# A change to a kernel

A Trainium2 kernel in raw Bass. Each change is traced through the code before it is run; then its result is given, and at the end why.

## The inputs

From the reference program:

~~~python
D_MODEL = 1024
BATCH = 1
SEQ = 256
DEPTH = 2
DEC_BATCH = 8
DEC_SEQ = 1
PAST_LEN = 2048
PAGE_SIZE = 128
N_MIXERS = 2
N_LRU_LAYERS = (DEPTH + 1) // 2
N_MLSTM_LAYERS = DEPTH // 2
CONV_W = 4
D_RNN = D_MODEL
LRU_BLOCKS = 16
LRU_BW = D_RNN // LRU_BLOCKS
LRU_C = 8.0
M_INNER = 2 * D_MODEL
M_HEADS = 4
M_HD = M_INNER // M_HEADS
QKV_BS = 4
M_CHUNK = 64
N_KEYS = 128
N_EXPERTS = N_KEYS * N_KEYS
P_HEADS = 8
P_DKEY = 256
P_HALF = P_DKEY // 2
P_TOPK = 16
PEER_BLOCK = 256
EPS = 1e-6
kernel_name = 'hybrid_rglru_mlstm_peer_adaln_step'
~~~

The reference program's inputs, by name, type and shape:

~~~text
x_prompt: float32 [1, 256, 1024]
x_sample: float32 [8, 1, 1024]
c_prompt: float32 [1, 1024]
c_sample: float32 [8, 1024]
state_lru_h: float32 [1, 8, 1024]
state_lru_conv: float32 [1, 8, 3, 1024]
state_mlstm_C: float32 [1, 8, 4, 512, 512]
state_mlstm_n: float32 [1, 8, 4, 512]
state_mlstm_m: float32 [1, 8, 4]
state_mlstm_conv: float32 [1, 8, 3, 2048]
w_ada: float32 [2, 1024, 6144]
b_ada: float32 [2, 6144]
norm_mix: float32 [2, 1024]
norm_ffn: float32 [2, 1024]
norm_f: float32 [1024]
lru_w_in: float32 [1, 1024, 2048]
lru_conv_w: float32 [1, 4, 1024]
lru_conv_b: float32 [1, 1024]
lru_w_a: float32 [1, 16, 64, 64]
lru_b_a: float32 [1, 1024]
lru_w_i: float32 [1, 16, 64, 64]
lru_b_i: float32 [1, 1024]
lru_lambda: float32 [1, 1024]
lru_w_out: float32 [1, 1024, 1024]
ml_w_in: float32 [1, 1024, 4096]
ml_conv_w: float32 [1, 4, 2048]
ml_conv_b: float32 [1, 2048]
ml_w_q: float32 [1, 512, 4, 4]
ml_w_k: float32 [1, 512, 4, 4]
ml_w_v: float32 [1, 512, 4, 4]
ml_w_ig: float32 [1, 6144, 4]
ml_b_ig: float32 [1, 4]
ml_w_fg: float32 [1, 6144, 4]
ml_b_fg: float32 [1, 4]
ml_skip: float32 [1, 2048]
ml_ln_g: float32 [1, 2048]
ml_w_out: float32 [1, 2048, 1024]
peer_w_q: float32 [2, 1024, 2048]
peer_keys: float32 [2, 8, 2, 128, 128]
peer_u: float32 [2, 16384, 1024]
peer_v: float32 [2, 16384, 1024]
~~~

## The kernel

This version passes the check below. Parts that the changes do not touch are left out, as marked.

~~~python
from contextlib import ExitStack
import concourse.bass as bass
from concourse import mybir
ALU = mybir.AluOpType
ACT = mybir.ActivationFunctionType
F32 = mybir.dt.float32
F32R = mybir.dt.float32r
U32 = mybir.dt.uint32
AX_X = mybir.AxisListType.X
P = 128
TILE = 1024
SLOTS = 8
HALVES = 4
PAIRS = SLOTS // 2
# ... lines 15 to 21 left out
def column_layout(D, D_RNN, M_INNER):
    at, out = 0, {}
# ... lines 24 to 32 left out
def tile_plan(D, D_RNN, M_INNER, DEPTH, N_KEYS):
    kd, kr, km = D // P, D_RNN // P, M_INNER // P
    at, first = 0, {}
# ... lines 36 to 39 left out
        first[name] = at
        at += n
    return first, at
def half_plan(D, D_RNN, M_INNER, N_KEYS):
    kd, kr, km = D // P, D_RNN // P, M_INNER // P
    at, first = 0, {}
# ... lines 46 to 48 left out
        first[name] = at
# ... lines 50 to 52 left out
def decoder_step(nc, stream, cols_d, consts_d, c_d, x_d, lru_h_d, lru_conv_d, ml_conv_d, ml_n_d, gates_d, C_d,
# ... lines 54 to 56 left out
    NSMP = lru_conv_d.shape[3]
    NPR = TOK - NSMP
    KM = ml_conv_d.shape[1]
    D, M_INNER = NC * P, KM * P
    HEADS = 4
    HC = KM // HEADS
    MHD = M_INNER // HEADS
    NSEQ = NSMP + 1
    KEYS = P
# ... lines 66 to 68 left out
    FIRST, NTILES = tile_plan(D, D, M_INNER, 2, KEYS)
    HALF = half_plan(D, D, M_INNER, KEYS)
# ... lines 71 to 73 left out
    with ExitStack() as ctx:
        def sb(name, shape, dt=F32):
            return ctx.enter_context(nc.sbuf_tensor(name, shape, dt))
        def sem(name):
            return ctx.enter_context(nc.semaphore(name))
# ... lines 79 to 104 left out
        w_hi, w_lo = w_parts[:, 0], w_parts[:, 1]
        g_hi, g_lo = g_parts[:, 0], g_parts[:, 1]
        ps = ctx.enter_context(nc.psum_tensor("ps", [P, 8, BANK], F32))
# ... lines 108 to 117 left out
        def scr(at, *shape):
            n = 1
            for s in shape:
                n *= s
            assert at + n <= 6144
            v = SCR[:, at:at + n]
            names = "abcd"[:len(shape)]
            if len(shape) == 1:
                return v
            return v.rearrange(f"p ({' '.join(names)}) -> p {' '.join(names)}", **dict(zip(names[1:], shape[1:])))
        def col(name, i=0, n=1):
            return cols[:, COL[name][0] + i:COL[name][0] + i + n]
# ... lines 130 to 132 left out
        scale = scr(512, NC, NSEQ)
# ... lines 134 to 143 left out
        MT = KM * TOK
        xm = big(0, KM, 3 + NPR)
        xms = big(KM * (3 + NPR), KM, 4, NSMP)
        MB = KM * (3 + NPR) + KM * 4 * NSMP
        xc, qT, kT, vT = (big(MB + i * MT, KM, TOK) for i in range(4))
        hT = vT
# ... lines 150 to 152 left out
        Cbuf = [big(MB + (1 + i // 4) * MT + i % 4 * 2 * MHD, 2, MHD) for i in range(8)]
        CBUFS = len(Cbuf)
        UNITS = 2 * NSMP * HEADS
        RB = VB + 4 * M_INNER
        assert RB == V_AT
        Cq = big(RB, MHD)
        v_raw = hT.rearrange("p c t -> p (c t)")
        GB = RB + M_INNER
# ... lines 161 to 173 left out
        qn = big(GB, KM, NSMP)
        qs = big(GB + 128, KM, NSMP)
        one_col = big(GB + 256, 2 * HEADS * NSMP - 1)
        em = big(0, HEADS, NPR)
# ... lines 178 to 185 stand in the diff
        mu_s = big(MT + KM * NSMP, HEADS, NSMP)
        std_s = big(MT + KM * NSMP + HEADS * NSMP, HEADS, NSMP)
        exp_f, zero, Frow, t_a, t_b, t_c = (scr(i * TOK, TOK) for i in range(6))
        G = big(0, KEYS, TOK)
# ... lines 190 to 202 left out
        ssum = scr(1944, NB, PH)
        EXP_ROWS, FREE_ROW = (40, 72, (TB + 16 * TOK + 2 * 2048) // TOK // 8 * 8), TC // TOK // 8 * 8
        picks = scr(0, NB, 3, PICKS)
        pickT = scr(1152, 3, TOK)
        minus_w = scr(0, TOK)
        OH = 4
        BY_ACT = 3
        oh_j = [scr(2048 + i * 1024, 4, KEYS) for i in range(OH)]
        oh_i = [scr(2048 + i * 1024 + 512, 4, KEYS) for i in range(OH)]
        pair_in = [sem(f"pair_in{i}") for i in range(PAIRS)]
        pairs_used = sem("pairs_used")
# ... lines 214 to 257 left out
        st_done = sem("st_done")
# ... lines 259 to 262 left out
        den_done = sem("den_done")
        num_done = sem("num_done")
        num_read = sem("num_read")
# ... lines 266 to 272 stand in the diff
        C_in = [sem(f"C_in{i}") for i in range(CBUFS)]
        C_out = [sem(f"C_out{i}") for i in range(CBUFS)]
        vb_done = sem("vb_done")
# ... lines 276 to 279 left out
        one_col_ready = sem("one_col_ready")
        qs_ready = sem("qs_ready")
        C_scaled = sem("C_scaled")
# ... lines 283 to 288 stand in the diff
        Cq_turned = sem("Cq_turned")
        hT_ready = sem("hT_ready")
        mu_done = sem("mu_done")
# ... lines 292 to 296 left out
        z_ready = sem("z_ready")
# ... lines 298 to 315 left out
        hi_ready = sem("hi_ready")
        lo_ready = [sem("lo_even_ready"), sem("lo_odd_ready")]
# ... lines 318 to 325 left out
        def u_tile_at(l, row):
            if mixed(l, row):
                k = 2 * (row - MIXED[0])
                return FIRST["u0_ada1"] + k, HALF["u0_ada1"] + 2 * k
            name, k = ("u0_end", row - MIXED[1]) if l == 0 and row >= MIXED[1] else (f"u{l}", row)
            return FIRST[name] + k, HALF[name] + 2 * k
        def half_of(n, half):
# ... lines 333 to 340 stand in the diff
        npr_ready = sem("npr_ready")
        block = ctx.enter_context(nc.Block())
        GROUPS = TOK // 4
# ... lines 344 to 346 left out
        def _(sp):
            def pair(n, slot):
                sp.dma_start(ring[:, 2 * slot:2 * slot + 2, :].rearrange("p a b -> p (a b)"),
# ... lines 350 to 363 stand in the diff
                pe.wait_ge(pair_in[(n0 + k) // 2 % PAIRS], (r + (n0 + k) // SLOTS + 1) * 16)
            def w_at(n0, k, c):
                return ring[:, (n0 + k) % SLOTS, c * P:(c + 1) * P]
            def begins(ins, n0, k):
                if (n0 + k) % 2 == 0:
                    ins.then_inc(pairs_used, 1)
            def mm(out, lhsT, rhs, start=True, stop=True, shared=False):
                return nc.tensor.matmul(out, lhsT, rhs, start=start, stop=stop, skip_group_check=shared)
            def split_chunk(out, n, j0, rounds=0, start=True, stop=True, v_row=None, norm=None):
                for half in range(2):
                    j = j0 + half
                    pe.wait_ge(lo_ready[half], rounds * SLOTS + (j // 2 + 1))
                    for i in range(4):
                        c = 4 * half + i
                        w = (w_hi[:, j % HALVES, i * P:(i + 1) * P], w_lo[:, j % HALVES, i * P:(i + 1) * P])
                        if v_row is None:
                            x_hi, x_lo = h_hi[:, c, :], h_lo[:, c, :]
                            first, end = start and c == 0, stop and c == NC - 1
                        else:
                            x_hi, x_lo = g_hi[:, v_row % 2, :], g_lo[:, v_row % 2, :]
                            out, first, end = ps[:, c, 0:TOK], start, stop
                        if norm is not None:
                            pe.wait_ge(h_ready, norm * NC + c + 1)
                        last = mm(out, w[0], x_hi, first, False)
# ... lines 388 to 411 left out
            def ada_tile(n, c, j0, rounds=0):
                for half in range(2):
                    j = j0 + half
                    pe.wait_ge(lo_ready[half], rounds * SLOTS + (j // 2 + 1))
# ... lines 416 to 436 left out
            for k in range(2 * NC):
# ... lines 438 to 441 left out
                if k > 0 and 2 * k % NC == 0:
                    part = 1 + 2 * k // NC
# ... lines 444 to 465 left out
            def peer(l):
# ... lines 467 to 489 left out
                def u_rows(r, first_row):
                    for k in range(SLOTS):
# ... lines 492 to 496 left out
                        rounds = r * 2 if mix else r
# ... lines 498 to 562 left out
            for j in range(3):
                need(n0, 2 * j)
                for c in range(KM):
# ... lines 566 to 570 left out
                    if j == 2 or c == 0:
                        first = mm(ps[:, 4 + n % 4, NPR:TOK], w, tokens(j, c, NPR, TOK))
# ... lines 573 to 612 left out
            last.then_inc(st_done, 1)
# ... lines 614 to 647 left out
            for hd in range(HEADS):
                for c in range(HC):
                    last = mm(ps[:, 7, P + hd * NSMP:P + (hd + 1) * NSMP], ones, qn[:, hd * HC + c, :],
                              c == 0, c == HC - 1)
# ... lines 652 to 656 left out
            def prompt_C(n):
                hd = n // HC
                if n >= 2:
                    pe.wait_ge(cp_copied, n - 1)
                for t in range(2):
                    mm(ps[:, 7, NPR + n:NPR + n + 1], kt[:, t, n * P:(n + 1) * P], ones[:, 0:1], t == 0, t == 1)
                for t in range(2):
                    last = mm(ps[:, 5 + n % 2, :], kt[:, t, n * P:(n + 1) * P],
                              vt[:, t, hd * MHD:(hd + 1) * MHD], t == 0, t == 1)
                last.then_inc(cp_done, 1)
            def spread_v(m):
                b, hd = m // HEADS, m % HEADS
                if m >= 2:
                    pe.wait_ge(C_new, 2 * (m - 2) + 2)
                mm(ps[:, m % 2, :], v_pick[:, b:b + 1].to_broadcast([2 * NSMP, P]),
                   v_stack[:, hd * MHD:(hd + 1) * MHD]).then_inc(vb_done, 1)
# ... lines 673 to 680 stand in the diff
                    o = ps[:, 2 + i, hd % 2 * NPR:(hd % 2 + 1) * NPR]
                    for c in range(HC):
                        last = mm(o, ones, src[:, hd * HC + c, 0:NPR], c == 0, c == HC - 1)
                last.then_inc(ready, 1)
            n0 = FIRST["ml_z"]
            spread_v(0)
            for m in range(NSMP * HEADS):
                if m + 1 < NSMP * HEADS:
                    spread_v(m + 1)
                if m < KM:
                    if m >= 2:
                        pe.wait_ge(z_ready, m - 1)
                    split_chunk(ps[:, 2 + m % 2, 0:TOK], n0 + m, HALF["ml_z"] + 2 * m)
# ... lines 694 to 697 left out
                for i in range(2):
                    if m == AT_MU + i:
                        pe.wait_ge(z_ready, KM)
                        head_sums(i, hT, mu_done)
                    if m == AT_VAR + i:
# ... lines 703 to 706 left out
            for e in range(HC):
# ... lines 708 to 710 left out
            last.then_inc(Cq_turned, 1)
            pe.wait_ge(hT_ready, 1)
            mm(ps[:, 2, 0:KM * NSMP], ones, hT[:, :, NPR:TOK]).then_inc(mu_done, 1)
# ... lines 714 to 719 stand in the diff
        @block.scalar
        def _(act):
            def flat(v):
                return v.rearrange("p c t -> p (c t)")
            def func(to, of, f, **kw_):
                return nc.scalar.activation(to, of, f, **kw_)
            def high(n, j0, rounds=0):
                act.wait_ge(pair_in[n // 2 % PAIRS], (rounds + n // SLOTS + 1) * 16)
                for half in range(2):
                    j = j0 + half
                    if j >= HALVES or not isinstance(rounds, int):
                        act.wait_ge(half_used, rounds * (2 * SLOTS) + (j - HALVES + 1))
                    func(w_hi[:, j % HALVES, :], half_of(n, half), ACT.Copy).then_inc(hi_ready, 1)
            def tile_used(j0, rounds=0):
                act.wait_ge(half_used, rounds * (2 * SLOTS) + (j0 + 2))
            act.dma_start(c_sb, c_d).then_inc(cond_in, 16)
            for to, of in ((cols[:], cols_d), (consts[:], consts_d), (x[:], x_d), (h0, lru_h_d)):
                act.dma_start(to, of).then_inc(inputs_in, 16)
# ... lines 738 to 740 left out
            func(c_parts[:, :, 0:NSEQ], c_sb, ACT.Copy).then_inc(c_hi_ready, 1)
            for t in range(NC):
                high(t, HALF["ada0"] + 2 * t)
            act.wait_ge(inputs_in, 16 * 5)
            def norm(n, stage=None):
# ... lines 746 to 754 left out
                if stage:
                    act.wait_ge(h_made, n * (NC + 1) + 1)
                    func(h_hi[:, :, NPR:TOK], h_raw[n][:, :, NPR:TOK], ACT.Copy).then_inc(h_hi_ready, 1)
# ... lines 758 to 767 left out
            func(lam8[:], col("lru_lambda", 0, NC), ACT.Abs).then_inc(lam_abs, 1)
            act.wait_ge(lam_abs, 1)
            func(lam8[:], lam8[:], ACT.Exp, scale=-1.0).then_inc(lam_exp, 1)
            norm(0, "lru_in")
            n0, j0 = FIRST["lru_in"], HALF["lru_in"]
# ... lines 773 to 782 left out
            for g, (to, bias) in enumerate(((ra, "lru_b_a"), (ig, "lru_b_i"))):
                for c in range(NC):
                    n = g * NC + c
                    act.wait_ge(lgate_done, n + 1)
                    func(to[:, c, :], ps[:, n % 6, 0:TOK], ACT.Sigmoid, bias=col(bias, c)).then_inc(lgate_act, 1)
            act.wait_ge(loga_ready, 1)
            for hf in HALVES_OF_NC:
                func(flat(ra[:, hf, :]), flat(la[:, hf, :]), ACT.Exp).then_inc(a_ready, 1)
            for i, hf in enumerate(HALVES_OF_NC):
                act.wait_ge(a_ready, i + 1)
                func(flat(la[:, hf, :]), flat(la[:, hf, :]), ACT.Tanh, scale=-1.0).then_inc(a_ready, 1)
            for i, hf in enumerate(HALVES_OF_NC):
                act.wait_ge(tt_ready, i + 1)
                func(flat(la[:, hf, :]), flat(la[:, hf, :]), ACT.Sqrt).then_inc(sqrt_ready, 1)
            def peer(l):
# ... lines 798 to 805 stand in the diff
                for k in range(2 * PH):
                    if k + 2 < 2 * PH:
                        high(n0 + k + 2, j0 + 2 * k + 4)
                    tile_used(j0 + 2 * k)
                    func(pq[:, k, :], ps[:, k % 4, 0:TOK], ACT.Copy).then_inc(pq_ready[l], 1)
                n = 0
                for b, (t0, nb) in enumerate(BLOCKS):
                    for q in range(4):
                        act.wait_ge(sc_done[l], n + 1)
                        func(flat(S[0:nb, b, 4 * q:4 * q + 4, :]), ps[0:nb, 4 + n % 4, :], ACT.Copy)\
# ... lines 816 to 824 left out
                def rows(r, first_row):
                    for row in range(first_row, first_row + SLOTS):
                        mix = mixed(l, row)
                        rounds = r * 2 if mix else r
                        for i in range(2 if mix else 1):
                            ahead = tile_of[row] + i + 2
                            if ahead < len(order):
# ... lines 832 to 838 left out
                at = 0
                for until in sorted({*EXP_ROWS, *MIXED, FREE_ROW, KEYS}):
# ... lines 841 to 846 left out
                    at = until
# ... lines 848 to 891 left out
            for k in range(KM + 2):
                if k + 2 < KM:
                    high(n0 + k + 2, j0 + 2 * k + 4)
                if k < KM:
                    tile_used(j0 + 2 * k)
                    last_tap(xc, xm, xms, k, KM, k % 4, "ml_conv_w", "ml_conv_b").then_inc(mx_copied, 1)
                if k >= 2:
                    act.wait_ge(conv_ready, k - 1)
                    func(xc[:, k - 2, :], xc[:, k - 2, :], ACT.Silu).then_inc(xc_ready, 1)
            n = 0
            for j, to in enumerate((qT, kT, vT)):
                for c in range(KM):
                    act.wait_ge(qkv_done, n + 1)
                    func(to[:, c, :], ps[:, 4 + n % 4, 0:TOK], ACT.Copy,
                         scale=float(MHD) ** -0.5 if j == 1 else 1.0).then_inc(qkv_act, 1)
# ... lines 907 to 910 left out
            func(exp_f[0:HEADS], exp_f[0:HEADS], ACT.Exp, scale=-1.0).then_inc(gate_exp, 1)
            n = 0
            for to, factor, nblocks in ((kt, float(MHD) ** -0.5, 2), (vt, 1.0, 3)):
                for b in range(nblocks):
                    nb = BLOCKS[b][1]
                    for q in range(KM // 4):
# ... lines 917 to 920 left out
                        else:
                            o = slice(q * BANK, (q + 1) * BANK)
                            func(v_stack[:, o], ps[0:2 * NSMP, n % 4, :], ACT.Copy,
                                 scale=col("v_sign")[0:2 * NSMP]).then_inc(v_signed, 1)
                            func(v_raw[0:2 * NSMP, o], ps[0:2 * NSMP, n % 4, :], ACT.Copy).then_inc(vk_copied, 1)
# ... lines 926 to 928 left out
            for i in range(2):
                last = func(flat(em[:, 2 * i:2 * i + 2, :]), ps[:, 6 + i, :], ACT.Exp, scale=-1.0)
            last.then_inc(em_ready, 1)
            act.wait_ge(rows_ready, 1)
            func(flat(srow[0:HEADS]), flat(srow[0:HEADS]), ACT.Exp).then_inc(srow_exp, 1)
# ... lines 934 to 941 left out
            n0, j0 = FIRST["ml_z"], HALF["ml_z"]
            for k in range(2):
                high(n0 + k, j0 + 2 * k)
            def scale_C(m):
                b, hd = m // HEADS, m % HEADS
                for q in range(2):
                    u = 2 * m + q
                    act.wait_ge(C_in[u % CBUFS], 16 * (u // CBUFS + 1))
                    C_u = flat(Cbuf[u % CBUFS])
                    func(C_u, C_u, ACT.Copy, scale=bc[:, hd, 0, b:b + 1]).then_inc(C_scaled, 1)
# ... lines 952 to 960 stand in the diff
                    k = m - 1
                    if k + 2 < KM:
                        high(n0 + k + 2, j0 + 2 * k + 4)
                    tile_used(j0 + 2 * k)
                    func(z[:, k, :], ps[:, 2 + k % 2, 0:TOK], ACT.Silu).then_inc(z_ready, 1)
                if m + 1 < NSMP * HEADS:
                    scale_C(m + 1)
                scale_rd(m)
# ... lines 969 to 979 stand in the diff
                        func(hsq[:, 8 * i:8 * i + 8, :], hT[:, 8 * i:8 * i + 8, 0:NPR], ACT.Square)\
                            .then_inc(hsq_ready, 1)
                    if m == AT_SQRT + i:
                        act.wait_ge(hvar_ready, i + 1)
                        func(flat(hstd[:, 2 * i:2 * i + 2]), flat(hstd[:, 2 * i:2 * i + 2]), ACT.Sqrt)\
                            .then_inc(hstd_ready, 1)
            act.wait_ge(hvar_ready, 3)
            func(flat(std_s), flat(std_s), ACT.Sqrt).then_inc(hstd_ready, 1)
            peer(1)
            norm(4)
        @block.gpsimd
        def _(pool):
            def joined(v):
# ... lines 993 to 1002 stand in the diff
                with pool.Fori(0, POOL_ROWS // SLOTS) as r:
                    for k in range(SLOTS):
                        j = j0 + 2 * k + 1
                        pool.wait_ge(hi_ready, r * (2 * SLOTS) + (j + 1))
                        nc.gpsimd.tensor_tensor(w_lo[:, j % HALVES, :], half_of(FIRST[f"u{l}"] + k, 1),
                                                w_hi[:, j % HALVES, :].bitcast(F32), ALU.subtract)\
                            .then_inc(lo_ready[1], 1)
            def differences(l):
                iota3 = iota.unsqueeze(1).to_broadcast([P, BY_ACT, KEYS])
                def build(r, s):
                    if not (isinstance(r, int) and r == 0):
                        pool.wait_ge(route_done[l], r * OH + (s + 1 - OH))
                    i3 = pickT[:, 0, bass.ds(r * (4 * OH) + 4 * s, BY_ACT)].unsqueeze(2)\
                        .to_broadcast([P, BY_ACT, KEYS])
                    nc.gpsimd.tensor_tensor(oh_i[s][:, 0:BY_ACT, :], iota3, i3, ALU.subtract)\
# ... lines 1018 to 1021 left out
                with pool.Fori(1, GROUPS // OH) as r:
# ... lines 1023 to 1034 left out
            pool.dma_start(nst, ml_n_d).then_inc(ml_inputs_in, 16)
            pool.dma_start(joined(xms[:, :, 0:3, :]), joined(ml_conv_d)).then_inc(ml_inputs_in, 16)
            pool.wait_ge(conv_ready, KM)
            pool.dma_start(ml_conv_p_o, xm[:, :, NPR:NPR + 3]).then_inc(ml_conv_stored, 16)
# ... lines 1039 to 1063 stand in the diff
            differences(1)
            pool.wait_ge(y_ready, 1)
# ... lines 1066 to 1073 stand in the diff
        def _(dve):
            count = [0]
            def link(ins):
                count[0] += 1
                ins.then_inc(dve_seq, 1)
                dve.wait_ge(dve_seq, count[0])
            vec = nc.vector
            tt, ts, stt = vec.tensor_tensor, vec.tensor_scalar, vec.scalar_tensor_tensor
            def flat(v):
                return v.rearrange("p c t -> p (c t)")
            def low(n, j0, r=0, halves=2):
                for half in range(halves):
                    j = j0 + half
                    dve.wait_ge(hi_ready, r * (2 * SLOTS) + (j + 1))
                    tt(w_lo[:, j % HALVES, :], half_of(n, half), w_hi[:, j % HALVES, :].bitcast(F32),
                       ALU.subtract).then_inc(lo_ready[half], 1)
            def tile_used(j0):
                dve.wait_ge(half_used, j0 + 2)
            def copy_part(l, j0):
                tile_used(j0)
                for half in range(2):
                    vec.tensor_copy(ada_rows[l][half][0:2 * NSEQ, :], ps[0:2 * NSEQ, 4 + half, :])\
                        .then_inc(ada_copied, 1)
            def minus_softplus(out, raw, e, z_, z2, p, scale_):
                link(ts(z_, e, 2.0, None, ALU.add))
                link(vec.reciprocal(z_, z_))
# ... lines 1100 to 1111 left out
            def norm(n, gain, l, part, stage):
# ... lines 1113 to 1118 left out
                ts(rstd, ps[:, 0, 0:TOK], 1.0 / D, EPS, ALU.mult, ALU.add).then_inc(ms_ready, 1)
                dve.wait_ge(rms_ready, n + 1)
                link(vec.reciprocal(rstd, rstd))
                hs_ = h[:, :, NPR:TOK]
                link(tt(hs_, x[:, :, NPR:TOK], rstd[:, NPR:TOK].unsqueeze(1).to_broadcast([P, NC, NSMP]), ALU.mult))
                link(tt(hs_, hs_, scale[:, :, 1:NSEQ], ALU.mult))
                tt(hs_, hs_, shift[:, :, 1:NSEQ], ALU.add).then_inc(h_made, 1)
                for c in range(NC + 2):
# ... lines 1127 to 1132 left out
                    if c >= 2:
                        dve.wait_ge(h_hi_ready, n * (NC + 1) + c)
                        stt(h_lo[:, c - 2, 0:NPR], h[:, c - 2, 0:NPR], shift[:, c - 2, 0:1],
                            h_hi[:, c - 2, 0:NPR].bitcast(F32), ALU.add, ALU.subtract).then_inc(h_ready, 1)
# ... lines 1137 to 1168 left out
            def modulation(l, first, n, seen):
                tt(mod[l][:, first:first + n, :],
                   ps[:, 7, first * NSEQ:(first + n) * NSEQ].rearrange("p (c s) -> p c s", s=NSEQ),
                   over_tokens(col(f"b_ada{l}", first, n), NSEQ), ALU.add).then_inc(mod_ready, 1)
# ... lines 1173 to 1198 left out
            for i, hf in enumerate(HALVES_OF_NC):
                dve.wait_ge(a_ready, i + 3)
                link(tt(bx[:, hf, :], ra[:, hf, :], ra[:, hf, :], ALU.mult))
                stt(la[:, hf, :], bx[:, hf, :], 1.0, la[:, hf, :], ALU.add, ALU.mult).then_inc(tt_ready, 1)
# ... lines 1203 to 1218 left out
            def peer(l):
# ... lines 1220 to 1223 left out
                def low_row():
                    row = rows[0]
                    if row < KEYS:
                        n, j = u_tile_at(l, row)
                        if row == POOL_ROWS:
                            dve.wait_ge(lo_ready[1], j // 2)
# ... lines 1230 to 1237 left out
                for b, (t0, nb) in enumerate(BLOCKS):
# ... lines 1239 to 1276 left out
                    tt(picks[0:nb, b, 2, :].rearrange("p (a k) -> p a k", a=PH), tp,
                       tp[:, :, 0:1].to_broadcast([nb, PH, TOPK]), ALU.subtract).then_inc(top_ready[l], 1)
# ... lines 1279 to 1339 left out
                def v_rows(r):
                    for k in range(SLOTS):
                        low(FIRST[f"v{l}"] + k, HALF[f"v{l}"] + 2 * k, r)
                        dve.wait_ge(g_hi_ready[l], r * SLOTS + (k + 1))
                        tt(g_lo[:, k % 2, :], BIG[:, bass.ds(r * (SLOTS * TOK) + k * TOK, TOK)],
                           g_hi[:, k % 2, :].bitcast(F32), ALU.subtract).then_inc(g_lo_ready[l], 1)
# ... lines 1346 to 1352 left out
            for k in range(1, KM + 1):
# ... lines 1354 to 1358 left out
                tap(xc, xm, xms, k - 1, KM, "ml_conv_w", 2).then_inc(conv_ready, 1)
            vec.tensor_copy(xm_twice.rearrange("p c (r b) -> p c r b", r=2),
                            xms[:, :, 3, :].unsqueeze(2).to_broadcast([P, KM, 2, NSMP])).then_inc(xm_twice_ready, 1)
            H_ = slice(0, HEADS)
            dve.wait_ge(gate_done, 1)
            vec.tensor_copy(Frow[0:2 * HEADS], ps[0:2 * HEADS, 4, 0:TOK]).then_inc(gate_rows, 1)
            ts(irow[H_], ps[H_, 4, 0:TOK], col("ml_b_ig")[H_], None, ALU.add)
            dve.wait_ge(gate_done, 2)
            ts(frow[H_], ps[H_, 5, 0:TOK], col("ml_b_fg")[H_], None, ALU.add).then_inc(gate_raw, 1)
            vec.tensor_copy(qs, qT[:, :, NPR:TOK]).then_inc(qs_ready, 1)
            vec.tensor_copy(kw, kT[:, :, NPR:TOK]).then_inc(qs_ready, 1)
            link(vec.memset(one_col, 0.0))
            vec.memset(one_col[:, HEADS * NSMP - 1:HEADS * NSMP], 1.0).then_inc(one_col_ready, 1)
            tt(v_pick[:], ident[0:2 * NSMP, 0:NSMP], ident[0:2 * NSMP, NSMP:2 * NSMP], ALU.add).then_inc(v_sel_ready, 1)
# ... lines 1373 to 1385 left out
            for q in range(KM // 4):
# ... lines 1387 to 1389 left out
                stt(vq, v_raw[0:2 * NSMP, q * BANK:(q + 1) * BANK], col("v_low")[0:2 * NSMP], vq.bitcast(F32),
                    ALU.mult, ALU.add).then_inc(v_stacked, 1)
# ... lines 1392 to 1398 left out
            vec.tensor_copy(gcol, ps[:, 6, 0:2 * HEADS]).then_inc(wexp_in, 1)
            dve.wait_ge(sbc_done, 1)
            link(vec.tensor_copy(bc.rearrange("p a b c -> p (a b c)"), ps[:, 7, 0:HEADS * 3 * NSMP]))
            def per_head(v):
                return v.rearrange("p (a c) b -> p a c b", a=HEADS)
            def factor_of(i):
                return bc[:, :, i, :].unsqueeze(2).to_broadcast([P, HEADS, HC, NSMP])
            link(tt(per_head(nst), per_head(nst), factor_of(0), ALU.mult))
            dve.wait_ge(qs_ready, 2)
            link(tt(per_head(kw), per_head(kw), factor_of(1), ALU.mult))
            link(tt(nst, nst, kw, ALU.add))
            tt(qn, qs, nst, ALU.mult).then_inc(sqn_ready, 1)
            dve.wait_ge(w_ready, 1)
            dve.wait_ge(st_done, 1)
# ... lines 1413 to 1415 left out
            for hd in range(HEADS):
                for b in range(2):
                    e0 = NPR - 1 if b == 0 else NPR + P - 1
                    kh = kt[:, b, hd * MHD:(hd + 1) * MHD]
                    last = ts(kh, kh, Wt[:, hd, e0:e0 + 1], None, ALU.mult)
            last.then_inc(kw_ready, 1)
            dve.wait_ge(den_done, 1)
            dve.wait_ge(em_ready, 1)
            for i in range(2):
# ... lines 1425 to 1432 stand in the diff
                   em[:, hd:hd + 1, :].to_broadcast([P, HC, NPR]), ALU.mult).then_inc(num_read, 1)
            dve.wait_ge(sden_done, 1)
            sd = ps[:, 7, P:P + HEADS * NSMP].rearrange("p (a b) -> p a b", a=HEADS)
            link(stt(sden, sd, -1.0, bc[:, :, 2, :], ALU.mult, ALU.max))
# ... lines 1437 to 1443 stand in the diff
                for q in range(2):
                    u = 2 * m + q
                    dve.wait_ge(C_scaled, u + 1)
                    for i in range(2):
                        C_i = Cbuf[u % CBUFS][:, i, :]
                        last = stt(C_i, ps[:, m % 2, :], kw[:, hd * HC + 2 * q + i, b:b + 1], C_i, ALU.mult, ALU.add)
# ... lines 1450 to 1466 stand in the diff
                        dve.wait_ge(mu_done, i + 1)
                        for j in range(2):
                            ph = part[:, j * HC:(j + 1) * HC]
                            last = stt(ph, ps[:, 2 + i, j * NPR:(j + 1) * NPR].unsqueeze(1)
                                       .to_broadcast([P, HC, NPR]), -1.0 / MHD, ph, ALU.mult, ALU.add)
                        last.then_inc(hc_ready, 1)
                    if m == AT_MS + i:
                        dve.wait_ge(var_done, i + 1)
                        ts(flat(hstd[:, 2 * i:2 * i + 2]), ps[:, 2 + i, :], 1.0 / MHD, EPS, ALU.mult, ALU.add)\
                            .then_inc(hvar_ready, 1)
                    if m == AT_SCALE + i:
# ... lines 1478 to 1497 stand in the diff
            def each_sample(name):
                return col(name, 0, KM).unsqueeze(2).to_broadcast([P, KM, NSMP])
            def head_sum(to, bank):
                link(vec.tensor_reduce(to, ps[:, bank, 0:KM * NSMP].rearrange("p (a c b) -> p a b c", a=HEADS, c=HC),
                                       AX_X, ALU.add))
            hs_ = hT[:, :, NPR:TOK]
            dve.wait_ge(Cq_turned, 1)
            tt(per_head(hs_), ps[:, 0, 0:KM * NSMP].rearrange("p (c a b) -> p a c b", a=HEADS, c=HC),
# ... lines 1506 to 1508 left out
            link(ts(mu_s, mu_s, -1.0 / MHD, None, ALU.mult))
            link(tt(per_head(hs_), per_head(hs_), each_chunk(mu_s), ALU.add))
            tt(hsq_s, hs_, hs_, ALU.mult).then_inc(hsq_ready, 1)
            dve.wait_ge(var_done, 3)
            head_sum(std_s, 3)
            ts(std_s, std_s, 1.0 / MHD, EPS, ALU.mult, ALU.add).then_inc(hvar_ready, 1)
            dve.wait_ge(hstd_ready, 3)
# ... lines 1516 to 1523 stand in the diff
            ts(rstd, ps[:, 0, 0:TOK], 1.0 / D, EPS, ALU.mult, ALU.add).then_inc(ms_ready, 1)
            dve.wait_ge(rms_ready, 5)
            link(vec.reciprocal(rstd, rstd))
            for c in range(NC):
                last = stt(h_raw[4][:, c, :], x[:, c, :], col("norm_f", c), rstd, ALU.mult, ALU.mult)
            last.then_inc(y_ready, 1)
def kernel(**inputs):
# ... lines 1531 to 1535 left out
    T, D = xpr.shape[1:]
    B = xsm.shape[0]
    DR, MI = a["lru_w_out"].shape[1], a["ml_w_out"].shape[1]
    NC, KM = D // P, MI // P
# ... lines 1540 to 1553 left out
    first, n_tiles = tile_plan(D, DR, MI, 2, P)
# ... lines 1555 to 1580 left out
    put("ml_z", tiles(w_in[:, MI:]))
# ... lines 1582 to 1646 left out
~~~

## The check

Each version is built for the chip and then run in the instruction-level simulator with its race detector on. The run must end, and the outputs must be finite and agree with the reference within bounds. A version can fail by a data race, a semaphore race, a deadlock, NaN or inf, wrong values, a read of memory that it has not written, or a refusal by the build. The simulator fills memory that was never written with NaN and refuses most reads of bytes that still belong to an earlier tile. The race detector takes semaphore waits and drains, with what follows from them, as order. Queue order serves between TensorE's matmuls and transposes, except in the row-tile case below; on another engine it does not order a compute instruction's write after an earlier compute instruction's read, whatever the distance. It also counts as data races, when nothing orders them, two engines on one PSUM bank and 32-partition quadrant, reads included; two matmuls from different row tiles of one tiling mode into one bank and quadrant; and two Pool instructions in which different Q7 cores both read or both write the same 16 partitions, the cores being counted from each operand's start partition. A wait on an engine's compute instruction covers its earlier compute instructions. Most reads of SBUF or PSUM bytes last written under another tensor's name are refused, padding included.

## Change 1, to the kernel above

~~~diff
--- before.py
+++ after.py
@@ -178,8 +178,9 @@
         Wt = scr(0, HEADS, 384)
         Sw = scr(1536, HEADS, 384)
         xm_twice = scr(4096, KM, 2 * NSMP)
-        rd = scr(0, MHD)
-        Cst = scr(1024, 2, MHD)
+        rd = [scr(0, MHD), scr(MHD, MHD)]
+        rd_more = scr(2 * MHD, MHD)
+        Cst = scr(3 * MHD, MHD)
         hsq = scr(2048, KM, NPR)
         hstd = big(GB + 384, HEADS, NPR)
         hsq_s = big(MT, KM, NSMP)
@@ -266,7 +267,7 @@
         kw_ready = sem("kw_ready")
         cp_done = sem("cp_done")
         cp_copied = sem("cp_copied")
-        cp_stored = [sem(f"cp_stored{i}") for i in range(2)]
+        cp_stored = sem("cp_stored")
         sbc_done = sem("sbc_done")
         sqn_ready = sem("sqn_ready")
         sden_done = sem("sden_done")
@@ -283,6 +284,10 @@
         C_new = sem("C_new")
         rd_scaled = sem("rd_scaled")
         rd_ready = sem("rd_ready")
+        rd_summed = sem("rd_summed")
+        hn_ready = sem("hn_ready")
+        hn_skipped = sem("hn_skipped")
+        hn_gated = sem("hn_gated")
         C_read = sem("C_read")
         skip_ready = sem("skip_ready")
         Cq_copied = sem("Cq_copied")
@@ -333,8 +338,7 @@
             return ring[:, n % SLOTS, half * BANK:(half + 1) * BANK]
         def C_uses(i):
             return len(range(i, UNITS, CBUFS))
-        AT_MU, AT_CENTRE, AT_SQUARE, AT_VAR, AT_MS, AT_SQRT, AT_SCALE, AT_SKIP, AT_Z = \
-            17, 18, 19, 21, 22, 23, 24, 26, 28
+        AT_MU, AT_CENTRE, AT_SQUARE, AT_VAR, AT_MS, AT_SQRT, AT_SCALE = 17, 18, 19, 21, 22, 23, 24
         POOL_ROWS = MIXED[0]
         lam_abs = sem("lam_abs")
         ml_conv_stored = sem("ml_conv_stored")
@@ -350,14 +354,50 @@
                              stream[n]).then_inc(pair_in[slot], 16)
             for n in range(PAIRS):
                 pair(n, n)
+            def rounds_of_pairs(first, end):
+                with sp.Fori(first, end) as r:
+                    for s in range(PAIRS):
+                        sp.wait_ge(pairs_used, r * PAIRS + (s - PAIRS + 1))
+                        pair(r * PAIRS + s, s)
+            def pairs(first, end):
+                for n in range(first, end):
+                    sp.wait_ge(pairs_used, n - PAIRS + 1)
+                    pair(n, n % PAIRS)
+            def half_C(C, u):
+                return C[u // 2][:, u % 2 * 2 * MHD:(u % 2 + 1) * 2 * MHD]
+            def flat(v):
+                return v.rearrange("p a b -> p (a b)")
+            def load_C(u):
+                sp.dma_start(flat(Cbuf[u % CBUFS]), half_C(C_d, u)).then_inc(C_in[u % CBUFS], 16)
             rounds = NTILES // 2 // PAIRS
-            with sp.Fori(1, rounds) as r:
-                for s in range(PAIRS):
-                    sp.wait_ge(pairs_used, r * PAIRS + (s - PAIRS + 1))
-                    pair(r * PAIRS + s, s)
-            for n in range(rounds * PAIRS, NTILES // 2):
-                sp.wait_ge(pairs_used, n - PAIRS + 1)
-                pair(n, n % PAIRS)
+            z0 = FIRST["ml_z"] // 2
+            ahead = z0 + PAIRS - 1
+            rounds_of_pairs(1, ahead // PAIRS)
+            pairs(ahead // PAIRS * PAIRS, ahead)
+            sp.wait_ge(qs_ready, 2)
+            sp.wait_ge(st_done, 1)
+            for u in range(CBUFS):
+                load_C(u)
+            LAG = 3
+            for u in range(UNITS):
+                sp.wait_ge(C_new, u + 1)
+                sp.dma_start(half_C(C_s_o, u), flat(Cbuf[u % CBUFS])).then_inc(C_out[u % CBUFS], 16)
+                if u % 4 == 3:
+                    n = u // 4
+                    sp.wait_ge(cp_copied, n + 1)
+                    sp.dma_start(C_p_o[n], Cst).then_inc(cp_stored, 16)
+                    if n < KM // 2:
+                        pairs(ahead + n, ahead + n + 1)
+                old = u - LAG
+                if old >= 0 and old + CBUFS < UNITS:
+                    sp.wait_ge(rd_ready, old + 1)
+                    sp.wait_ge(C_out[old % CBUFS], 16 * (old // CBUFS + 1))
+                    load_C(old + CBUFS)
+            ahead += KM // 2
+            again = -(-ahead // PAIRS)
+            pairs(ahead, again * PAIRS)
+            rounds_of_pairs(again, rounds)
+            pairs(rounds * PAIRS, NTILES // 2)
         @block.tensor
         def _(pe):
             def need(n0, k, r=0):
@@ -673,8 +713,8 @@
             def read_C(m):
                 b, hd = m // HEADS, m % HEADS
                 at = 2 * HEADS * NSMP // 2 - 1 - (hd * NSMP + b)
-                pe.wait_ge(rd_ready, m + 1)
-                mm(ps[0:HEADS * NSMP, 4, :], one_col[:, at:at + HEADS * NSMP], rd,
+                pe.wait_ge(rd_summed, m + 1)
+                mm(ps[0:HEADS * NSMP, 4, :], one_col[:, at:at + HEADS * NSMP], rd[m % 2],
                    m == 0, m == NSMP * HEADS - 1).then_inc(C_read, 1)
             def head_sums(i, src, ready):
                 for hd in (2 * i, 2 * i + 1):
@@ -714,6 +754,7 @@
             pe.wait_ge(hsq_ready, 3)
             mm(ps[:, 3, 0:KM * NSMP], ones, hsq_s).then_inc(var_done, 1)
             pe.wait_ge(mly_ready, 1)
+            pe.wait_ge(hn_gated, KM // 2)
             residual_out("ml_out", hT, KM)
             peer(1)
             norm_sum(4)
@@ -798,8 +839,7 @@
                 norm(2 * l + 1, f"wq{l}")
                 if l == 1:
                     act.wait_ge(stores, 16 * 6)
-                    for i in range(2):
-                        act.wait_ge(cp_stored[i], 16 * KM // 2)
+                    act.wait_ge(cp_stored, 16 * KM)
                     for i in range(CBUFS):
                         act.wait_ge(C_out[i], 16 * C_uses(i))
                 n0, j0 = FIRST[f"wq{l}"], HALF[f"wq{l}"]
@@ -952,9 +992,15 @@
             def scale_rd(m):
                 b, hd = m // HEADS, m % HEADS
                 act.wait_ge(C_new, 2 * m + 1)
+                if m >= 2:
+                    act.wait_ge(C_read, m - 1)
+                func(rd[m % 2], Cbuf[2 * m % CBUFS][:, 0, :], ACT.Copy, scale=qs[:, hd * HC, b:b + 1])\
+                    .then_inc(rd_scaled, 1)
+                act.wait_ge(C_new, 2 * m + 2)
                 if m >= 1:
-                    act.wait_ge(C_read, m)
-                func(rd, Cbuf[2 * m % CBUFS][:, 0, :], ACT.Copy, scale=qs[:, hd * HC, b:b + 1]).then_inc(rd_scaled, 1)
+                    act.wait_ge(rd_summed, m)
+                func(rd_more, Cbuf[(2 * m + 1) % CBUFS][:, 0, :], ACT.Copy, scale=qs[:, hd * HC + 2, b:b + 1])\
+                    .then_inc(rd_scaled, 1)
             scale_C(0)
             for m in range(NSMP * HEADS):
                 if 1 <= m <= KM:
@@ -969,11 +1015,12 @@
                 if m % 2 == 0:
                     n = m // 2
                     act.wait_ge(cp_done, n + 1)
-                    if n >= 2:
-                        act.wait_ge(cp_stored[n % 2], 16 * (n // 2))
-                    func(Cst[:, n % 2, :], ps[:, 5 + n % 2, :], ACT.Copy).then_inc(cp_copied, 1)
-                if m < KM:
-                    func(xc[:, m, :], xc[:, m, :], ACT.Copy, scale=col("ml_skip", m)).then_inc(skip_ready, 1)
+                    if n >= 1:
+                        act.wait_ge(cp_stored, 16 * n)
+                    func(Cst, ps[:, 5 + n % 2, :], ACT.Copy).then_inc(cp_copied, 1)
+                if KM <= m < KM + KM // 2:
+                    for c in (2 * (m - KM), 2 * (m - KM) + 1):
+                        func(xc[:, c, :], xc[:, c, :], ACT.Copy, scale=col("ml_skip", c)).then_inc(skip_ready, 1)
                 for i in range(2):
                     if m == AT_SQUARE + i:
                         act.wait_ge(hc_ready, i + 1)
@@ -993,10 +1040,6 @@
                 return v.rearrange("p c j b -> p c (j b)")
             def flat(v):
                 return v.rearrange("p a b -> p (a b)")
-            def half_C(C, u):
-                return C[u // 2][:, u % 2 * 2 * MHD:(u % 2 + 1) * 2 * MHD]
-            def load_C(u):
-                pool.dma_start(flat(Cbuf[u % CBUFS]), half_C(C_d, u)).then_inc(C_in[u % CBUFS], 16)
             def low_rows(l):
                 j0 = HALF[f"u{l}"]
                 pool.wait_ge(lo_ready[1], j0 // 2)
@@ -1039,25 +1082,36 @@
             pool.dma_start(joined(ml_conv_s_o), joined(xms[:, :, 1:4, :])).then_inc(ml_conv_stored, 16)
             pool.wait_ge(rows_ready, 1)
             pool.dma_start(m_o, mrow[0:HEADS, NPR - 1:TOK]).then_inc(stores, 16)
-            pool.wait_ge(qs_ready, 2)
-            pool.wait_ge(st_done, 1)
-            for u in range(CBUFS):
-                load_C(u)
             pool.wait_ge(sqn_ready, 1)
             pool.dma_start(n_s_o, nst).then_inc(stores, 16)
-            LAG = 4
-            for u in range(UNITS):
-                pool.wait_ge(C_new, u + 1)
-                pool.dma_start(half_C(C_s_o, u), flat(Cbuf[u % CBUFS])).then_inc(C_out[u % CBUFS], 16)
-                if u % 4 == 3:
-                    n = u // 4
-                    pool.wait_ge(cp_copied, n + 1)
-                    pool.dma_start(C_p_o[n], Cst[:, n % 2, :]).then_inc(cp_stored[n % 2], 16)
-                old = u - LAG
-                if old >= 0 and old + CBUFS < UNITS:
-                    pool.wait_ge(rd_ready, old // 2 + 1)
-                    pool.wait_ge(C_out[old % CBUFS], 16 * (old // CBUFS + 1))
-                    load_C(old + CBUFS)
+            def low_z(k):
+                j = HALF["ml_z"] + 2 * k + 1
+                pool.wait_ge(hi_ready, j + 1)
+                nc.gpsimd.tensor_tensor(w_lo[:, j % HALVES, :], half_of(FIRST["ml_z"] + k, 1),
+                                        w_hi[:, j % HALVES, :].bitcast(F32), ALU.subtract).then_inc(lo_ready[1], 1)
+            def sum_rd(m):
+                pool.wait_ge(rd_ready, 2 * m + 2)
+                nc.gpsimd.tensor_tensor(rd[m % 2], rd[m % 2], rd_more, ALU.add).then_inc(rd_summed, 1)
+            def finish_h(k):
+                pool.wait_ge(hn_ready, 2 * k + 2)
+                pool.wait_ge(skip_ready, KM)
+                of = (slice(None), slice(2 * k, 2 * k + 2), slice(0, NPR))
+                nc.gpsimd.tensor_tensor(hT[of], hT[of], xc[of], ALU.add).then_inc(hn_skipped, 1)
+                pool.wait_ge(hn_skipped, k + 1)
+                nc.gpsimd.tensor_tensor(hT[of], hT[of], z[of], ALU.mult).then_inc(hn_gated, 1)
+            pool.wait_ge(lo_ready[1], HALF["ml_z"] // 2)
+            for k in range(2):
+                low_z(k)
+            for m in range(NSMP * HEADS):
+                if m >= 1:
+                    sum_rd(m - 1)
+                if 1 <= m < KM - 1:
+                    low_z(m + 1)
+                if m > AT_SCALE:
+                    finish_h(m - AT_SCALE - 1)
+            sum_rd(NSMP * HEADS - 1)
+            for k in range(NSMP * HEADS - AT_SCALE - 1, KM // 2):
+                finish_h(k)
             pool.wait_ge(npr_ready, 1)
             pool.dma_start(n_p_o, npr).then_inc(stores, 16)
             low_rows(1)
@@ -1066,8 +1120,7 @@
             pool.dma_start(y_o, h_raw[4]).then_inc(stores, 16)
             pool.wait_ge(stores, 16 * 7)
             pool.wait_ge(ml_conv_stored, 16 * 2)
-            for i in range(2):
-                pool.wait_ge(cp_stored[i], 16 * KM // 2)
+            pool.wait_ge(cp_stored, 16 * KM)
             for i in range(CBUFS):
                 pool.wait_ge(C_out[i], 16 * C_uses(i))
         @block.vector
@@ -1425,8 +1478,8 @@
                 e = flat(em[:, 2 * i:2 * i + 2, :])
                 link(stt(e, ps[:, 4 + i, :], -1.0, e, ALU.mult, ALU.max))
                 link(tt(e, ps[:, 4 + i, :], e, ALU.max))
-            link(vec.reciprocal(flat(em), flat(em)))
             for hd in range(HEADS):
+                link(vec.reciprocal(em[:, hd, :], em[:, hd, :]))
                 dve.wait_ge(num_done, hd + 1)
                 tt(hT[:, hd * HC:(hd + 1) * HC, 0:NPR],
                    ps[:, hd % 2 * 2:hd % 2 * 2 + 2, :].rearrange("p a (b t) -> p (a b) t", b=2),
@@ -1437,7 +1490,7 @@
             link(tt(sden, sd, sden, ALU.max))
             link(vec.reciprocal(sden, sden))
             for k in range(2):
-                low(FIRST["ml_z"] + k, HALF["ml_z"] + 2 * k)
+                low(FIRST["ml_z"] + k, HALF["ml_z"] + 2 * k, halves=1)
             def update_C(m):
                 b, hd = m // HEADS, m % HEADS
                 dve.wait_ge(vb_done, m + 1)
@@ -1450,17 +1503,17 @@
                     last.then_inc(C_new, 1)
             def sum_rd(m):
                 b, hd = m // HEADS, m % HEADS
-                dve.wait_ge(rd_scaled, m + 1)
-                for c in range(1, HC):
-                    link(stt(rd, Cbuf[(2 * m + c // 2) % CBUFS][:, c % 2, :], qs[:, hd * HC + c, b:b + 1], rd,
-                             ALU.mult, ALU.add))
-                dve.sem_inc(rd_ready, 1)
+                for q, to in enumerate((rd[m % 2], rd_more)):
+                    u = 2 * m + q
+                    dve.wait_ge(rd_scaled, u + 1)
+                    stt(to, Cbuf[u % CBUFS][:, 1, :], qs[:, hd * HC + 2 * q + 1, b:b + 1], to, ALU.mult, ALU.add)\
+                        .then_inc(rd_ready, 1)
             for m in range(NSMP * HEADS):
                 update_C(m)
                 if m >= 1:
                     sum_rd(m - 1)
                 if 1 <= m < KM - 1:
-                    low(FIRST["ml_z"] + m + 1, HALF["ml_z"] + 2 * m + 2)
+                    low(FIRST["ml_z"] + m + 1, HALF["ml_z"] + 2 * m + 2, halves=1)
                 for i in range(2):
                     part = hT[:, 8 * i:8 * i + 8, 0:NPR]
                     if m == AT_CENTRE + i:
@@ -1478,20 +1531,12 @@
                         dve.wait_ge(hstd_ready, i + 1)
                         hs_ = hstd[:, 2 * i:2 * i + 2]
                         link(vec.reciprocal(hs_, hs_))
-                        ph = part.rearrange("p (a c) t -> p a c t", a=2)
-                        link(tt(ph, ph, hs_.unsqueeze(2).to_broadcast([P, 2, HC, NPR]), ALU.mult))
-                    if m == AT_SKIP + i:
-                        dve.wait_ge(skip_ready, KM)
                         for c in range(8 * i, 8 * i + 8):
-                            last = stt(hT[:, c, 0:NPR], hT[:, c, 0:NPR], col("ml_ln_g", c), xc[:, c, 0:NPR],
-                                       ALU.mult, ALU.add)
-                        link(last)
-                    if m == AT_Z + i:
-                        dve.wait_ge(z_ready, KM)
-                        tt(part, part, z[:, 8 * i:8 * i + 8, 0:NPR], ALU.mult)
+                            stt(hT[:, c, 0:NPR], hT[:, c, 0:NPR], col("ml_ln_g", c), hstd[:, c // HC, :],
+                                ALU.mult, ALU.mult).then_inc(hn_ready, 1)
             sum_rd(NSMP * HEADS - 1)
             vec.tensor_copy(npr, ps[:, 7, NPR:NPR + KM]).then_inc(npr_ready, 1)
-            dve.wait_ge(C_read, UNITS // 2)
+            dve.wait_ge(C_read, NSMP * HEADS)
             vec.tensor_copy(Cq[0:HEADS * NSMP], ps[0:HEADS * NSMP, 4, :]).then_inc(Cq_copied, 1)
             def each_chunk(v):
                 return v.unsqueeze(2).to_broadcast([P, HEADS, HC, NSMP])
@@ -1516,8 +1561,10 @@
             link(vec.reciprocal(std_s, std_s))
             link(tt(per_head(hs_), per_head(hs_), each_chunk(std_s), ALU.mult))
             link(tt(hs_, hs_, each_sample("ml_ln_g"), ALU.mult))
+            dve.wait_ge(skip_ready, KM)
             link(tt(hs_, hs_, xc[:, :, NPR:TOK], ALU.add))
             tt(hs_, hs_, z[:, :, NPR:TOK], ALU.mult).then_inc(mly_ready, 1)
+            dve.wait_ge(lo_ready[1], HALF["wq1"] // 2)
             residual(2, 1, 2)
             peer(1)
             dve.wait_ge(ssq_done, 5)
~~~

### Trace

1. The hunks, in order.
   - Buffers: `rd` becomes two 512-word views at SCR 0 and 512, `rd_more` takes 1024, and `Cst` shrinks to one view at 1536.
   - Semaphores: `cp_stored` becomes one; `rd_summed`, `hn_ready`, `hn_skipped`, `hn_gated` are new. `AT_SKIP`, `AT_Z` go.
   - SP: pair streaming is split around the C loads and stores, which move from Pool. `LAG` goes from 4 to 3, and `rd_ready` counts units.
   - PE: `read_C` waits `rd_summed` and reads `rd[m % 2]`; `residual_out` also waits `hn_gated` at 8.
   - ACT: `cp_stored` waits, two scalings in `scale_rd`, single `Cst`, `ml_skip` scaling moved to m = 16..23.
   - Pool: C traffic out; `low_z`, `sum_rd`, `finish_h` in; final waits changed.
   - DVE: reciprocal per head, `low(..., halves=1)`, shorter `sum_rd`, normalisation fused with `ml_ln_g`, skip and gate removed, waits on `skip_ready` and `lo_ready[1]` added.

2. Sizes: `ps[:, 6 + i, :]` covers two heads of NPR, so NPR = 256; NSMP = 8, TOK = 264, KM = 16, HC = 4, MHD = 512, UNITS = 64, CBUFS = 8. The four scratch views end at 2048, where `hsq` starts and runs to 6144, the asserted limit.

3. Do the new scratch views land on live bytes? `Wt` holds 0..1536 and `Sw` 1536..3072. ACT's first `rd` write waits `C_new` 1, a DVE instruction later than the last DVE read of `Wt`. That DVE instruction waited `vb_done`, a PE instruction later than the score matmuls. `Cst` waits `cp_done`. Only 512..1024 is newly occupied in this phase; views in left-out lines are not judged.

4. rd pipeline, m = 0: ACT writes `rd[0]` after `C_new` 1 (`rd_scaled` 1) and `rd_more` after `C_new` 2 (`rd_scaled` 2). DVE waits 1, then 2, adds chunks 1 and 3, and `rd_ready` reaches 2. Pool waits 2, adds, `rd_summed` 1; PE waits 1.
   - m = 1: `rd[1]` is fresh, and `rd_more` waits `rd_summed` 1, so Pool has read it.
   - m = 2: `rd[0]` waits `C_read` 1, so PE has read it.
   - m = 31 (units 62, 63): Pool's trailing `sum_rd` waits 64; PE waits 32; DVE waits `C_read` 32. Columns `hd * HC`, `hd * HC + 2` and `hd * HC + 2 * q + 1` cover all four chunks.
   - DVE's read of its own `Cbuf` write is ordered through `C_new` to ACT and back by `rd_scaled`.

5. Can a C load overwrite a unit still read? SP reloads after `rd_ready` old+1, a DVE read which itself followed ACT's read, and after the full `C_out` count. For old = 0 this is SP iteration 3, loading unit 8. The last is old = 55 at u = 58, loading unit 63. One DMA per buffer semaphore is in flight at a time. The DMA page of the Trainium skill says that only the full 16 means landed; all these waits use full multiples.

6. Do the first C loads, over `qT` and `kT`, lose order by moving? They keep `qs_ready` 2 and `st_done` 1. Pool's earlier `rows_ready` wait is gone; it concerns the `mrow` store. Whether every PE read of `kT` precedes `st_done` lies in left-out lines, so this remains a small uncertainty.

7. Does SP starve the weight ring? With z0 the first ml_z pair, pairs through z0+2 are issued before the C loop; the last waits count z0-1, reached in the qkv tiles ahead of `st_done`. Inside, n = 0 at u = 3 waits `C_new` 4 and `pairs_used` z0, satisfied by ml_z tile 0, and loads tiles 6 and 7. ACT needs tile 6 at m = 5, while u = 3 needs only m = 1. At n = 7, u = 31 needs `C_new` 32 (m = 15) and pair z0+7 (tile 14). The resumed ranges continue without gap: `ahead` to `again * PAIRS`, the Fori, the tail.

8. Does `Cst` close a cycle? ACT at m = 2n waits `cp_stored` 16n, issued at u = 4n-1 after `C_new` 4n (DVE iteration 2n-1). ACT supplied that DVE step through `scale_C(2n-1)` earlier. SP also needs `rd_ready` 4n-3, which comes after sum 2n-2 begins in DVE iteration 2n-1. No dependence runs back to ACT m = 2n. One store at a time uses the single semaphore.

9. Could Pool's `low_z` and DVE race on `lo_ready[1]`? Pool first waits `HALF["ml_z"] // 2`, all earlier odd halves, DVE's included. DVE no longer increments it in ml_z, and waits `HALF["wq1"] // 2` before later work. That needs exactly 16 Pool increments between: tiles 0, 1, then m+1 for m = 1..14, which is 16. `residual_out` takes no half index, so ml_out is taken to add none. `low_rows(1)` waits again before Pool's next turn.
   - w_lo reuse: `hi_ready` j+1 follows ACT's `half_used` wait on half j-4, so PE has finished it.
   - Progress: PE tile m needs Pool iteration m-1, hence `rd_ready` 2(m-1), DVE iteration m-1, and `spread_v(m-1)`, issued at PE iteration m-2.

10. Does `finish_h` read `z` with no `z_ready` wait? It waits `skip_ready` 16, whose last increment is ACT m = 23. ACT wrote `z` chunk 15 at m = 16, before any of those increments' last, and a wait on an engine's compute instruction covers its earlier compute instructions. Closed. DVE's sample gate gains the same wait, replacing the removed `z_ready`.

11. `hT` ordering: DVE's 8 fused ops for i = 0 at m = 24 follow `hstd_ready`, an ACT instruction after ACT's Square read and after PE's sums, and they depend on the centring through `hc_ready`. The reciprocal is linked. Pool k = 0 at m = 25 waits `hn_ready` 2; k = 4 at m = 29 waits 10, from DVE m = 25; k = 7 runs after the loop. Add and multiply are separated by `hn_skipped` k+1. PE waits `hn_gated` 8. DVE's concurrent sample work uses columns 256..263, Pool columns 0..255.

12. Could late `finish_h` stall the loop? Pool m = 25 does `sum_rd(24)` first; DVE m = 24 needs ACT's square root at m = 23, DVE m = 25 ACT's at m = 24. Neither waits on Pool's later steps.

13. Arithmetic and legality: (h·g·hstd + skip)·z equals the old order. The per-head reciprocal is linked before use. Pool operands are all SBUF over 128 partitions, and no Pool operand is in PSUM, which the PSUM page of the Trainium skill forbids. Later SCR writers in peer(1) follow `cp_stored` 256 through ACT, and earlier ones `C_read` 32.

14. Forecast: no printed line opens a fault. The riskiest new access is Pool's read of `z` without its own semaphore, closed by `pool.wait_ge(skip_ready, KM)`. The left-out order of `kT` readers and scratch views is the remaining doubt. The version is expected to pass.

Verdict before the run: it passes the check (chance of passing: 82 in 100).

### Result

The version passed the check. It also gave the right result on a Trainium2 chip.

## Why change 1 passed

A near version deadlocked:

~~~text
DeadlockException: Deadlock detected!
simulate(): machine quiescent with 42 timeline(s) still parked — deadlock:
  core 0 I-10417: parked on SemWait { wait: SyncWait { sync_type: semaphore, id: 204, ant_name: Some("hvar_ready"), wait_mode: sem_ge_imm, wait_value: Some(3), wait_reg: None }, receive_overhead_ns: 8 }
  core 0 I-12049: parked on SemWait { wait: SyncWait { sync_type: semaphore, id: 243, ant_name: Some("lo_odd_ready"), wait_mode: sem_ge_imm, wait_value: Some(432), wait_reg: None }, receive_overhead_ns: 8 }
[cut]
~~~

From that version to this one:

~~~diff
--- before.py
+++ after.py
@@ -1537,5 +1537,5 @@
             sum_rd(NSMP * HEADS - 1)
             vec.tensor_copy(npr, ps[:, 7, NPR:NPR + KM]).then_inc(npr_ready, 1)
-            dve.wait_ge(C_read, UNITS)
+            dve.wait_ge(C_read, NSMP * HEADS)
             vec.tensor_copy(Cq[0:HEADS * NSMP], ps[0:HEADS * NSMP, 4, :]).then_inc(Cq_copied, 1)
             def each_chunk(v):
@@ -1562,4 +1562,5 @@
             link(tt(per_head(hs_), per_head(hs_), each_chunk(std_s), ALU.mult))
             link(tt(hs_, hs_, each_sample("ml_ln_g"), ALU.mult))
+            dve.wait_ge(skip_ready, KM)
             link(tt(hs_, hs_, xc[:, :, NPR:TOK], ALU.add))
             tt(hs_, hs_, z[:, :, NPR:TOK], ALU.mult).then_inc(mly_ready, 1)
~~~

The easiest break is the count on `C_read`. `read_C(m)` makes one increment per sample and head, by `.then_inc(C_read, 1)`, and its stop flag `m == NSMP * HEADS - 1` marks the last of 8 × 4 = 32. The change splits the work per m into two units for `rd_scaled` and `rd_ready`, so those reach 64, but PE still does one matmul per m. `dve.wait_ge(C_read, NSMP * HEADS)` asks for 32, the value `UNITS // 2` gave before.

The near version asked for `UNITS` = 64, which nothing can supply. DVE stops before the Cq copy and never makes the third `hvar_ready` increment, after `head_sum(std_s, 3)`. The message's wait for `hvar_ready` 3 is likely `act.wait_ge(hvar_ready, 3)`. The wait for `lo_odd_ready` 432 is likely Pool's in `low_rows(1)`, fed by DVE's later odd halves. The DVE wait itself is not in the part of the message that is printed.

The deciding rule comes from the code: a wait for more increments than the program makes never ends. The message shows the deadlock.

The trace in hindsight. The forecast was right. Step 4 decided it: it counted 32 `rd_summed` waits on PE against "DVE waits `C_read` 32", the count that the near version missed.

Step 8 is false: "SP also needs `rd_ready` 4n-3". At u = 4n-1 that wait comes after the `Cst` store; the last one before it is at u = 4n-2, for 4n-4 (4 for n = 2). The conclusion stands, with a looser dependence.

Steps 6, 7 and 9 rested partly on left-out lines: the readers of `kT`, where `begins` is called, and "ml_out is taken to add none". Step 3 left unseen views unjudged. The pass settles these doubts for the check; the right result on a chip agrees.

To carry over. When a change splits one step into two units and doubles some semaphore counts, recount every waited value against the loop that increments that semaphore, since others, like `C_read` here, still count once per step.
